# A change to a kernel

A Trainium2 kernel in Tile. Each change is traced through the code before it is run; then its result is given, and at the end why.

## The inputs

From the reference program:

~~~python
D_MODEL = 1024
BATCH = 1
SEQ = 2048
DEPTH = 1
CHUNK = 64
D_MIX = D_MODEL
EPS = 1e-6
NEG = -1e30
ATT_HEAD_DIM = 64
D_ATT = D_MIX // 4
ATT_HEADS = D_ATT // ATT_HEAD_DIM
ATT_LEFT_CHUNKS = 8
ATT_BAND = (ATT_LEFT_CHUNKS + 1) * CHUNK
MAX_REL = 128
N_REL = 2 * MAX_REL + 1
D_ML = D_MIX // 2
ML_HEADS = 4
ML_HEAD_DIM = D_ML // ML_HEADS
ML_CONV = 4
D_CONV = D_MIX - D_ATT - D_ML
CONV_WIDTH = 31
IN_SIZES = (D_ATT, D_ATT, D_ATT, D_ATT,
            D_ML, D_ML, D_ML, D_ML, D_ML,
            ML_HEADS, ML_HEADS,
            D_CONV, D_CONV, D_CONV)
D_IN = 4 * D_ATT + 5 * D_ML + 2 * ML_HEADS + 3 * D_CONV
kernel_name = "hybrid_chunk_attn_mlstm_conformer_conv"
_first_inputs = setup_inputs
_narrow_inputs = setup_inputs
~~~

The reference program's inputs, by name, type and shape:

~~~text
x: float32 [1, 2048, 1024]
norm_g: float32 [1, 1024]
w_in: float32 [1, 1024, 4360]
att_q_g: float32 [1, 64]
att_k_g: float32 [1, 64]
att_rel_bias: float32 [1, 4, 257]
ml_qk_conv_w: float32 [1, 4, 1024]
ml_qk_conv_b: float32 [1, 1024]
ml_b_i: float32 [1, 4]
ml_b_f: float32 [1, 4]
ml_out_g: float32 [1, 512]
cv_dw_w: float32 [1, 31, 256]
cv_dw_b: float32 [1, 256]
cv_ln_g: float32 [1, 256]
cv_ln_b: float32 [1, 256]
w_out: float32 [1, 1024, 1024]
~~~

## The kernel

This version passes the check below. Parts that the changes do not touch are left out, as marked.

~~~python
import collections
from contextlib import ExitStack
import concourse.bass as bass
import concourse.tile as tile
from concourse import mybir
from concourse.masks import make_identity
from concourse._compat import with_exitstack
F32 = mybir.dt.float32
F32R = mybir.dt.float32r
AF = mybir.ActivationFunctionType
ALU = mybir.AluOpType
AX = mybir.AxisListType
P = 128
S = 2048
D = 1024
TQ = 512
NQ = S // TQ
NB = TQ // P
KT = D // P
CS = 0.25 * 128.0 ** -0.5
# ... lines 21 to 31 stand in the diff
PLAN = ([("kv", TM, 8)] + [(f"c{a}{j}", CM, 2) for j in range(2) for a in "ba"]
# ... lines 33 to 42 stand in the diff
for _n, _k, _c in PLAN:
    PIECES[_n] = list(range(_at, _at + _c))
    _at += _c
NPIECE = _at
GATED = set(PIECES["qg"])
def order_of(q):
    return [f"out{i}" for i in range(8)] if q == NQ else (LATER if q else FIRST) + TAIL
LOG = None
@with_exitstack
def kernel_body(ctx: ExitStack, tc: tile.TileContext, x, xT, wp, wq, norm_g, qg, kg, bias, far,
                       mcw, mcb, gb, ml_g, cvw, cvb, ln_g, ln_b, out):
    nc = tc.nc
    PE, V, A, G = nc.tensor, nc.vector, nc.scalar, nc.gpsimd
    free = {"V": 0.0, "A": 0.0, "G": 0.0, "D": 0.0}
    wrote, read, grain = {}, {}, {}
    class Pool:
        def __init__(self, name, bufs, space=None):
            self.bufs, self.rings = bufs, {}
            self.pool = ctx.enter_context(tc.tile_pool(name=name, bufs=bufs, **({"space": space} if space else {})))
        def old(self, tag, bufs=None):
            ring = self.rings.get(tag, [])
            bufs = bufs or self.bufs
            return max([v for k, v in ends[ring[-bufs]].items()] + [0.0]) if len(ring) >= bufs else 0.0
        def tile(self, shape, dt, name, tag, bufs=None, cut=None, **k):
            t = self.pool.tile(shape, dt, name=name, tag=tag, **({"bufs": bufs} if bufs else {}), **k)
            n = t.tensor.name
            ends[n] = {"old": self.old(tag, bufs)}
            wrote[n, -1] = ends[n]["old"]
            if cut:
                grain[n] = cut
            self.rings.setdefault(tag, []).append(n)
            return t
    ends = collections.defaultdict(dict)
    const = Pool("const", 1)
    wpool = Pool("wpool", 2)
    dram = Pool("dram", 1, bass.MemoryType.DRAM)
    xpool = Pool("xpool", 2)
    io = Pool("io", 2)
    sl = Pool("sl", 2)
    sm = Pool("sm", 3)
    ps_mm = Pool("ps_mm", 2, bass.MemoryType.PSUM)
    ps_s = Pool("ps_s", 1, bass.MemoryType.PSUM)
    ps_t = Pool("ps_t", 2, bass.MemoryType.PSUM)
    ps_o = Pool("ps_o", 1, bass.MemoryType.PSUM)
    def ctile(shape, name, dt=F32):
# ... lines 88 to 102 stand in the diff
    mhalf = ctile([P, 16], "mhalf")
    G.memset(mhalf, -0.5)
    gx = ctile([P, KT], "gx")
# ... lines 106 to 120 left out
        dma(out=gqk, in_=qg.partition_broadcast(P))
        dma(out=kg_t, in_=kg.partition_broadcast(P))
        V.scalar_tensor_tensor(out=gqk, in0=gqk, scalar=0.125, in1=kg_t, op0=ALU.mult, op1=ALU.mult)
        dma(out=cvw_t, in_=cvw)
        V.tensor_scalar_mul(cvw_t, cvw_t, 0.5)
        dma(out=cvb_t, in_=cvb)
        dma(out=bias_t, in_=bias.rearrange("h p k -> p h k"))
        dma(out=far_t, in_=far.partition_broadcast(P))
        G.memset(bias_t[0:64, :, 192:256], NEG)
        dma(out=gb_t, in_=gb.partition_broadcast(P))
        dma(out=mcw_t, in_=mcw)
        dma(out=mcb_t, in_=mcb)
        dma(out=mlg, in_=ml_g)
        V.tensor_scalar_mul(mlg, mlg, 0.5)
        dma(out=lng, in_=ln_g)
        dma(out=lnb, in_=ln_b)
# ... lines 137 to 154 left out
    clk = {"t": 0.0, "tap": 0.0}
# ... lines 156 to 163 left out
        at = ap.offset % pitch
# ... lines 165 to 168 left out
    def busy(*aps):
        return max([max(read.get(k, 0.0), wrote.get(k, 0.0)) for ap in aps for k in keys(ap)]
                   + [wrote.get((ap.tensor.name, -1), 0.0) for ap in aps] + [0.0])
# ... lines 172 to 186 left out
    class Engine:
        def __init__(self, eng, key):
            self.eng, self.key = eng, key
        def __getattr__(self, name):
            fn = getattr(self.eng, name)
            def call(*a, **k):
                i = fn(*a, **k)
                aps = [v for v in a if isap(v)]
                out_ = [k["out"]] if "out" in k else aps[:1]
                aps = aps if "out" in k else aps[1:]
                acc = [k["accum_out"]] if isap(k.get("accum_out")) else []
# ... lines 198 to 217 left out
    V, A, G = Engine(V, "V"), Engine(A, "A"), Engine(G, "G")
    def dma(out, in_):
        start = max(clk["t"], rdy(in_), busy(out), free["D"])
        free["D"] = start + 4 * size(out) * out.shape[0] / 330e3
        was_read(in_, free["D"] + 1.0)
        was_written(out, free["D"] + 2.2)
        nc.sync.dma_start(out=out, in_=in_)
# ... lines 225 to 236 left out
    def mm(out_, lhsT, rhs, start, stop, share=1.0):
# ... lines 238 to 244 left out
    def spawn(gen, wait=0.0):
        c = {"g": gen, "r": clk["t"] + wait, "done": False}
        chains.append(c)
        return c
    def step(c):
        try:
            d = next(c["g"])
            c["r"] = clk["t"] + d if isinstance(d, (int, float)) else rdy(*d)
        except StopIteration:
            c["done"] = True
            chains.remove(c)
    def pace():
        while taps and free["V"] <= clk["t"] and clk["t"] - clk["tap"] >= TAP:
            clk["tap"] = clk["t"]
            fn, i = taps.pop(0)
            fn(i)
    def tick():
        for c in list(chains):
            if not c["done"] and c["r"] <= clk["t"]:
                step(c)
# ... lines 265 to 270 stand in the diff
                    if not c["done"]:
                        step(c)
                pace()
            else:
                t = min([c["r"] for c in chains] + ([until] if until is not None else []))
                if taps and free["V"] < t:
                    t = min(t, max(free["V"], clk["tap"] + TAP) + 0.01)
                stall(max(t, clk["t"] + 0.01), what)
                pace()
    def need(*aps, what=""):
        t = max([rdy(*aps)] + [wrote.get((ap.tensor.name, -1), 0.0) for ap in aps])
        if t > clk["t"]:
            wait_for(lambda: clk["t"] >= t, what or aps[0].tensor.name, t)
# ... lines 284 to 299 left out
    seq = [i for q, u in order for i in PIECES[u]]
# ... lines 301 to 303 left out
    st = {"raw": 0, "next": 0, "used": 0, "at": 0, "lag": 0}
    raws = {}
    late = []
    box = {}
    def cols(i):
        return 528 if i in GATED else 512
    ring = []
    def ring_free():
        return len(ring) < WB or ring[-WB]()
    def new_w(i, j):
        flat = wpool.tile([P, 1056], F32R, name=f"w_{i}", tag="w", bufs=WB)
# ... lines 315 to 331 stand in the diff
    def feeder():
        while st["next"] < len(seq):
            j = st["next"]
            i = seq[j]
            raw_fetch()
            while late and rdy(late[0][1]) <= clk["t"]:
                keep(*late.pop(0))
            if not ring_free():
                yield 0.1
            elif not fresh[j]:
# ... lines 342 to 345 left out
                dma(out=f(w), in_=f(kept[i]))
                ready[j] = w
                st["next"] += 1
            elif j not in raws or rdy(raws[j]) > clk["t"] or free["A"] > clk["t"] + 1.0:
                yield 0.1
            else:
                w = new_w(i, j)
                raw = raws.pop(j)
# ... lines 354 to 359 stand in the diff
    def spent(n=1):
        for _ in range(n):
            ready.pop(st["used"])
            st["used"] += 1
    def next_unit(name):
        q, u = order[st["at"]]
        assert u == name, (u, name)
        st["at"] += 1
        return u
    def piece(j):
        wait_for(lambda: j in ready, "piece")
        need(ready[j])
# ... lines 372 to 378 stand in the diff
        ps = ps_mm.tile([P, 512], F32, name=f"pmm_{u}", tag="mm")
# ... lines 380 to 387 stand in the diff
        n = 264 if gated else 512
        step_ = 2 if gated else 1
        j0 = st["used"]
        ps = ps_new(u)
        c = slice(b * P, (b + 1) * P)
        i = 0
        for k in range(KT):
            w = piece((st["used"] if b == NB - 1 else j0 + k // step_))
            w = w[:, :, (k % step_) * n:(k % step_ + 1) * n] if gated else w
            need(xt[:, :, k, c])
            for s_, m_ in PASS:
                mm(ps[:, 0:n], xt[:, s_, k, c], w[:, m_, :], i == 0, i == 3 * KT - 1)
# ... lines 400 to 404 left out
    def cm(xt, u, ks=None):
        next_unit(u)
        ps = ps_new(u)
        i = 0
        for k in range(KT):
            w = piece(st["used"]).rearrange("p a (k c) -> p a k c", k=4)
            if ks is not None:
                wait_for(lambda: k in ks, f"{u} k{k}")
            need(xt[:, :, k, :])
            for s_, m_ in PASS:
                mm(ps, w[:, s_, k % 4, :], xt[:, m_, k, :], i == 0, i == 3 * KT - 1)
                i += 1
                tick()
            if k % 4 == 3:
                spent()
        return ps
    def split_to(mt, k, src):
        A.copy(out=mt[:, 0, k, :], in_=src)
        yield (mt[:, 0, k, :],)
        V.tensor_tensor(out=mt[:, 1, k, :], in0=src, in1=f(mt[:, 0, k, :]), op=ALU.subtract)
    done = set()
    def x_first(xt):
        rs = sm.tile([P, NB], F32, name="xrs", tag="xrs", bufs=2)
        ss = sm.tile([P, 2 * NB], F32, name="xss", tag="xss", bufs=1)
        xs = [io.tile([P, D], F32, name="xs", tag="io", padded_shape=[P, 1056]) for _ in range(2)]
        big = io.tile([P, 2, D], F32, name="xbig", tag="og", bufs=1, cut=D)
        xs += [big[:, i, :] for i in range(2)]
        for b in range(NB):
# ... lines 433 to 439 stand in the diff
            t = xs[b]
            yield (t,)
# ... lines 442 to 454 stand in the diff
            for hk in range(2):
                yield from bank_wait()
                pt, pt_ = bank("pxt")
# ... lines 458 to 473 stand in the diff
            yield max(0.0, busy(big) - clk["t"])
            for i in range(2):
                dma(out=big[:, i, :], in_=x[q * TQ + (b + i) * P:q * TQ + (b + i + 1) * P, :])
            for i in range(2):
                t = big[:, i, :]
                while rdy(t) > clk["t"] or ps_s.old("s") > clk["t"]:
                    yield max(0.05, max(rdy(t), ps_s.old("s")) - clk["t"])
                dump = ps_s.tile([P, D], F32, name="pdump", tag="s")
                A.activation(out=dump, in_=t, func=AF.Square, accum_out=ss[:, b + i:b + i + 1])
        yield (ss,)
# ... lines 484 to 490 stand in the diff
        yield from bank_wait()
# ... lines 492 to 506 stand in the diff
                t = xk[k - 2]
                yield (t, rb)
                yield max(0.0, busy(xt[:, 0, k - 2, :]) - clk["t"])
# ... lines 510 to 544 stand in the diff
    def do_kv(q, xt):
        next_unit("kv")
        cs = []
        for b in range(NB):
# ... lines 549 to 558 stand in the diff
        yield from norm_heads(raw, "q")
# ... lines 560 to 583 stand in the diff
        pend = []
        items = []
        qc = None
        att = [spawn(scores(q, items, pend)), spawn(attend(q, pend, ao))]
# ... lines 588 to 593 stand in the diff
        qb = q * NB + b
        n = min(qb + 1, 5)
        r0 = (qb + 1 - n) % 8
# ... lines 597 to 604 left out
        pss = ps_s.tile([P, 1024], F32, name="pss", tag="s")
        o_ = off
        for (c_, w_) in pieces:
# ... lines 608 to 614 stand in the diff
        if n == 5:
            V.memset(pss[64:128, off:off + 64], NEG)
        if lo:
            nf = sm.tile([P, 1], F32, name="nf", tag="nf")
            V.tensor_tensor_reduce(out=pr[:, 0:lo], in0=pss[:, off:off + lo],
# ... lines 620 to 622 left out
        V.tensor_tensor_reduce(out=pr[:, lo:nk], in0=pss[:, off + lo:off + nk],
                               in1=bias_t[:, h, 256 - nk + lo:256],
                               scale=-1.0, scalar=first, op0=ALU.add, op1=ALU.min, accum_out=nm)
        return pr, nm, n, qb
    def scores(q, items, pend):
        for i in range(4 * NB):
            while not items or len(pend) >= DEPTH:
# ... lines 630 to 639 stand in the diff
            spawn(soft(entry, pr[:, 0:n * P], nm, li))
    def soft(entry, pr, nm, li):
        yield (nm, pr)
        A.activation(out=pr, in_=pr, func=AF.Exp, scale=-1.0, bias=nm, accum_out=li)
        yield (li, pr)
        V.reciprocal(out=li, in_=li)
        V.tensor_scalar(out=pr, in0=pr, scalar1=li, scalar2=None, op0=ALU.mult)
        entry["ok"] = True
    def attend(q, pend, ao):
        pair = []
        for i in range(4 * NB):
            while not pend or not pend[0]["ok"]:
                yield 0.15
            e = pend[0]
            pr, n, qb, b_, h_ = e["pr"], e["n"], e["qb"], e["b"], e["h"]
# ... lines 655 to 661 stand in the diff
                yield from bank_wait()
                pt, pt_ = bank("ptp")
                for t in range(a0, a1):
                    tp(pt[:, t - a0, :], pr[:, t * P:(t + 1) * P])
                if eng is A:
                    A.copy(out=pT[:, a0:a1, :], in_=pt[:, 0:a1 - a0, :])
                else:
# ... lines 669 to 674 stand in the diff
                for t in range(n):
                    for hh in range(2):
# ... lines 677 to 682 stand in the diff
    def do_v(q, xt, vt):
        next_unit("v")
        for b in range(NB):
            ps = tm(xt, "v", b)
            A.copy(out=vt[:, :, b, 0:128], in_=ps.rearrange("p (h c) -> p h c", h=4))
            ps_done(ps)
    def gates(q, gt, FR, dd, cols, dec):
        fr = gt[:, 4:8, :].rearrange("p h b -> p (h b)")
        z = sm.tile([P, 16], F32, name="gz_", tag="gz_", bufs=1)
        z2 = sm.tile([P, 16], F32, name="gz2", tag="gz2", bufs=1)
        pp = sm.tile([P, 16], F32, name="gpp", tag="gpp", bufs=1)
        V.tensor_scalar(out=z, in0=fr, scalar1=-1.0, scalar2=None, op0=ALU.mult)
        V.tensor_tensor(out=z, in0=z, in1=fr, op=ALU.min)
        A.activation(out=z, in_=z, func=AF.Exp)
        yield (z,)
        V.tensor_scalar(out=z2, in0=z, scalar1=2.0, scalar2=None, op0=ALU.add)
        V.reciprocal(out=z2, in_=z2)
        V.tensor_tensor(out=z, in0=z, in1=z2, op=ALU.mult)
        V.tensor_tensor(out=z2, in0=z, in1=z, op=ALU.mult)
        V.tensor_scalar(out=pp, in0=z2, scalar1=1.0 / 17, scalar2=None, op0=ALU.mult)
        for j in (15, 13, 11, 9, 7, 5, 3):
            V.scalar_tensor_tensor(out=pp, in0=pp, scalar=1.0 / j, in1=z2, op0=ALU.add, op1=ALU.mult)
        V.scalar_tensor_tensor(out=pp, in0=pp, scalar=1.0, in1=z, op0=ALU.add, op1=ALU.mult)
        V.tensor_scalar(out=z, in0=fr, scalar1=0.0, scalar2=None, op0=ALU.min)
# ... lines 707 to 717 stand in the diff
        V.tensor_tensor_scan(out=rb, data0=rf, data1=zrow, initial=0.0, op0=ALU.add, op1=ALU.add)
        V.tensor_tensor(out=rc, in0=rc, in1=rb, op=ALU.subtract)
        V.tensor_tensor_scan(out=rcm, data0=rc, data1=rc, initial=NEG, op0=ALU.max, op1=ALU.max)
        yield (rcm, rb)
        yield from bank_wait()
        pt, pt_ = bank("ptr")
        tp(pt[0:1, 0, 0:NR], rcm[:, 127:128], NR)
        tp(pt[0:1, 0, NR:2 * NR], rb[:, 127:128], NR)
        row = sm.tile([1, 5, NR], F32, name="row", tag="row", bufs=1)
        V.tensor_copy(out=row[:, 0:2, :], in_=pt[0:1, 0, 0:2 * NR].rearrange("p (a b) -> p a b", a=2))
# ... lines 728 to 735 left out
        V.tensor_copy(out=m0.rearrange("p (h b) -> p h b", h=4), in_=mst[:, :, 0:NB])
        nx = row[:, 4, :]
        V.tensor_tensor(out=nx, in0=row[:, 0, :], in1=m0, op=ALU.max)
        V.tensor_scalar(out=nx, in0=nx, scalar1=-1.0, scalar2=None, op0=ALU.mult)
        dr = row[:, 2, :]
        V.tensor_tensor(out=dr, in0=m0, in1=nx, op=ALU.add)
        A.activation(out=dr, in_=dr, func=AF.Exp)
        yield (row,)
        dma(out=dd, in_=dr)
        dma(out=dec, in_=dd[0, :].partition_broadcast(P))
        yield from bank_wait()
        pt, pt_ = bank("ptc")
        tp(pt[0:NR, 0, 0:1], m0, 1)
        tp(pt[0:NR, 0, 1:2], nx, 1)
# ... lines 750 to 756 stand in the diff
        A.activation(out=rf, in_=rc, func=AF.Exp, bias=col[:, 1:2])
        yield (R2,)
        dma(out=FR, in_=R2)
        V.tensor_tensor(out=rb, in0=R2[:, 0, :], in1=rb, op=ALU.subtract)
        A.activation(out=rb, in_=rb, func=AF.Exp)
        yield (R,)
        yield from bank_wait()
        pt, pt_ = bank("ptw")
        for i, r in enumerate((rc, rf, rb)):
# ... lines 766 to 771 stand in the diff
    def do_o(q, xt):
        next_unit("o")
        og = io.tile([P, NB, 512], F32, name="og", tag="og", bufs=1, cut=P)
        for b in range(NB):
            ps = tm(xt, "o", b)
            A.activation(out=og[:, b, :], in_=ps, func=AF.Tanh, scale=0.5)
            ps_done(ps)
# ... lines 779 to 788 stand in the diff
        for j in range(3):
            V.scalar_tensor_tensor(out=acc, in0=raw[:, j:j + 512], scalar=mcw_t[:, i, j:j + 1], in1=acc,
                                   op0=ALU.mult, op1=ALU.add)
        G.tensor_copy(out=mch[:, i, :], in_=raw[:, 512:515])
        yield (acc,)
# ... lines 794 to 806 stand in the diff
        yield (dt, cols)
        for b in range(NB):
            V.scalar_tensor_tensor(out=dt[:, b, :], in0=dt[:, b, :], scalar=cols[:, 0, h, b:b + 1],
# ... lines 810 to 816 stand in the diff
        yield (k2,)
        yield from bank_wait()
        pk, pk_ = bank("pk")
        for b in range(NB):
            tp(pk[:, b, :], k2[:, b * P:(b + 1) * P])
        V.tensor_tensor(out=kw, in0=pk, in1=cols[:, 1, h, :].unsqueeze(2).to_broadcast([P, NB, P]),
                        op=ALU.mult)
        shut(pk_)
        while "q2" not in hb or "og" not in box:
            yield 0.5
        q2 = hb["q2"]
        og = box["og"]
        yield (q2, dt, iw)
        yield from bank_wait()
        pS, pS_ = bank("pS")
        for b in range(NB):
            c = slice(b * P, (b + 1) * P)
            mm(pS[:, b, :], k2[:, c], q2[:, c], True, True)
        V.scalar_tensor_tensor(out=dt, in0=pS, scalar=CS, in1=dt, op0=ALU.mult, op1=ALU.mult)
# ... lines 836 to 842 stand in the diff
            c = slice(b * P, (b + 1) * P)
            vv = vt[:, h, b, :]
            yield (dt, iw, kw, cst[h])
            while ps_o.old("o") > clk["t"] or rdy(dt, iw, kw, cst[h]) > clk["t"]:
                yield max(0.05, max(ps_o.old("o"), rdy(dt, iw, kw, cst[h])) - clk["t"])
            pp = ps_o.tile([P, 2, 256], F32, name="pp", tag="o")
            pu, ph = pp[:, 0, :], pp[:, 1, :]
            mm(pu[:, 0:129], kw[:, b, :], vv, True, True)
            mm(ph[:, 0:129], dt[:, b, :], vv, True, False)
            mm(ph[:, 0:129], iw[:, c], cst[h], False, True)
            V.scalar_tensor_tensor(out=cst[h], in0=cst[h], scalar=dec[:, h * NB + b:h * NB + b + 1],
                                   in1=pu[:, 0:129], op0=ALU.mult, op1=ALU.add)
            rd = sm.tile([P, 1], F32, name="rd", tag="rd")
            em = cols[:, 2, h, b:b + 1]
            V.tensor_scalar(out=rd, in0=ph[:, 128:129], scalar1=-1.0, scalar2=em, op0=ALU.mult, op1=ALU.max)
            V.scalar_tensor_tensor(out=rd, in0=ph[:, 128:129], scalar=em, in1=rd, op0=ALU.max, op1=ALU.max)
            V.reciprocal(out=rd, in_=rd)
            hm = og[:, b, hs]
# ... lines 861 to 867 stand in the diff
        yield (rs,)
        for b in range(NB):
            A.activation(out=og[:, b, hs], in_=og[:, b, hs], func=AF.Copy, scale=rs[:, b:b + 1])
        hb["want"] = True
        while ("z", h) not in box:
            yield 0.3
        yield (og[:, :, hs],)
        yield from bank_wait()
        pt, pt_ = bank("pto")
        for b in range(NB):
            tp(pt[:, b, :], og[:, b, hs])
        gz = box.pop(("z", h))
        V.scalar_tensor_tensor(out=gz, in0=pt.rearrange("p a b -> p (a b)"), scalar=mlg[:, h:h + 1], in1=gz,
                               op0=ALU.mult, op1=ALU.mult)
        shut(pt_)
# ... lines 883 to 904 stand in the diff
        ua = io.tile([P, 1056], F32, name="cvu", tag="io", cut=544)
        u = ua[:, 0:544]
        acc = ua[:, 544:1056]
# ... lines 908 to 913 stand in the diff
            A.activation(out=acc, in_=u[:, CW - 1:CW + 511], func=AF.Identity, scale=cvw_t[:, j, CW - 1:CW],
                         bias=cvb_t[:, j:j + 1])
            yield (acc,)
            taps.extend([(tap, i) for i in range(CW - 1)])
            box["taps", j] = True
        def tap(i):
            V.scalar_tensor_tensor(out=acc, in0=u[:, i:i + 512], scalar=cvw_t[:, j, i:i + 1], in1=acc,
                                   op0=ALU.mult, op1=ALU.add)
        spawn(first())
        return acc, u
    def ln_chain(convs, mt):
        while taps or not box.get(("taps", 1)) or not box.get(("taps", 0)):
# ... lines 926 to 931 left out
        for b in range(NB):
            yield from bank_wait()
# ... lines 934 to 942 left out
            rs = sm.tile([P, 1], F32, name="brs", tag="brs")
# ... lines 944 to 948 left out
        for j in range(2):
            while ("cz", j) not in box:
                yield 0.3
            yield (y[0], y[1])
            yield from bank_wait()
# ... lines 954 to 958 left out
            A.activation(out=t, in_=pt, func=AF.Tanh, scale=lng[:, j:j + 1], bias=lnb[:, j:j + 1])
            A.activation(out=u, in_=pt, func=AF.Identity, scale=lng[:, j:j + 1], bias=lnb[:, j:j + 1])
# ... lines 961 to 972 stand in the diff
        ps_done(ps)
        box[key] = t
    def att_gate(g, ps, ao):
# ... lines 976 to 1000 stand in the diff
    init_state()
    xks = None
    lnc = None
    for q in range(NQ):
        convs, heads, att, kdeps, gc = [], [], [], [], None
# ... lines 1006 to 1012 stand in the diff
                kdeps = do_kv(q, xt)
            elif u[:2] == "cb":
                if lnc:
                    wait_for(lambda: lnc["done"])
                convs.append(do_conv(q, xt, int(u[2]), xks))
            elif u == "qg":
                gt = sm.tile([P, 8, NB], F32, name="gt", tag="gt", bufs=1)
                ao = io.tile([P, 2, TQ], F32, name="ao", tag="ao", bufs=1)
                att = do_qg(q, xt, gt, ao, kdeps)
                cols_ = sm.tile([P, 3, 4, NB], F32, name="cols", tag="cols", bufs=2)
                dec = sm.tile([P, 4 * NB], F32, name="dec", tag="dec", bufs=2)
                FR = dram.tile([4 * NB, 2, P], F32, name="fr", tag="fr", bufs=2)
                dd = dram.tile([1, 4 * NB], F32, name="dd", tag="dd", bufs=2)
                gc = spawn(gates(q, gt, FR, dd, cols_, dec))
            elif u == "v":
                vt = io.tile([P, 4, NB, 129], F32, name="vt", tag="vt", bufs=1)
                G.memset(vt.rearrange("p h b c -> p (h b) c")[:, :, 128:129], 1.0)
                do_v(q, xt, vt)
            elif u == "o":
                if "stat" in box:
                    st_ = box.pop("stat")
                    wait_for(lambda: st_["done"], "stat")
                box["og"] = do_o(q, xt)
            elif u[:2] == "mk":
                h = int(u[2])
                if h == 0:
                    box["mT"] = (xtile(f"mT_{q}"), q, set())
                heads.append(do_head(q, xt, h, vt, gc, cols_, dec, FR, heads[-1] if heads else None))
                if h == 3:
                    lnc = spawn(ln_chain(convs, box["mT"]))
            elif u[0] == "z":
                hb = heads[int(u[1])]
                wait_for(lambda: "want" in hb, u)
                step(spawn(gate(cm(xt, u), "gz", ("z", int(u[1])))))
            elif u[:2] == "cz":
                step(spawn(gate(cm(xt, u), "cz", (u[:2], int(u[2])))))
            elif u[:2] == "az":
# ... lines 1050 to 1062 stand in the diff
def _columns():
    import numpy as np
    o = np.cumsum([0, 256, 256, 256, 256, 512, 512, 512, 512, 512, 4, 4, 256, 256, 256])
    aq, ak, av, az, mq, mk, mv, mo, mz, mi, mf, ca, cb, cz = (int(v) for v in o[:14])
    r = np.arange
    c = {"kv": r(ak, ak + 512), "qg": np.concatenate([r(aq, aq + 256), r(mi, mi + 8)]), "v": r(mv, mv + 512),
         "o": r(mo, mo + 512)}
    for h in range(4):
        for n, b in (("mk", mk), ("mq", mq), ("z", mz)):
            c[f"{n}{h}"] = r(b + P * h, b + P * h + P)
    for j in range(2):
        for n, b in (("cb", cb), ("ca", ca), ("cz", cz), ("az", az)):
            c[f"{n}{j}"] = r(b + P * j, b + P * j + P)
    return c
def kernel(**inputs):
# ... lines 1078 to 1087 left out
    wp = np.zeros((NPIECE, P, 512), np.float32)
    for n, kind, _ in PLAN:
        w = w_out[:, :, P * int(n[3:]):P * int(n[3:]) + P] if n.startswith("out") else w_in[:, :, sel[n]]
        if n == "qg":
            wq = w.reshape(4, 2, P, 264).transpose(0, 2, 1, 3).reshape(4, P, 528)
# ... lines 1093 to 1118 left out
    for name, a in arrays.items():
        a = np.ascontiguousarray(a)
        feed[f"in_{name}"] = a
        args.append(nc.dram_tensor(f"in_{name}", a.shape, _mybir.dt.from_np(a.dtype),
                                   kind="ExternalInput").ap())
    args.append(nc.dram_tensor("out_0", (D, S), F32, kind="ExternalOutput").ap())
# ... lines 1125 to 1128 left out
~~~

## The check

Each version is built for the chip and then run in the instruction-level simulator with its race detector on. The run must end, and the outputs must be finite and agree with the reference within bounds. A version can fail by a data race, a semaphore race, a deadlock, NaN or inf, wrong values, a read of memory that it has not written, or a refusal by the build. The simulator fills memory that was never written with NaN and refuses most reads of bytes that still belong to an earlier tile. Tile gives a tile its slot at its first write; tiles of one tag take their slots in the order in which the code first writes them, while other ready work may be reordered; a deadlock over slots is found when the kernel is built.

## Change 1, to the kernel above

~~~diff
--- before.py
+++ after.py
@@ -21,11 +21,11 @@
 EPS = 1e-6
 NEG = -1e30
 CW = 31
-WB = 12
-LAG = 5
-XB, HB, AB, MB = 5, 4, 2, 1
-PTB, QSB, PRB = 2, 1, 3
+WB = 10
+LAG = 4
 DEPTH = 3
+SLOTS = {"X": (5, 512), "W": (4, 528), "H": (5, 512), "A": (2, 512), "M": (1, 516), "Q": (1, 768), "B": (2, 256), "R": (3, 640),
+         "T": (2, 640)}
 TAP = 1.2
 SEM = 0.12
 TM, CM = "tm", "cm"
@@ -33,10 +33,10 @@
         + [("qg", TM, 4), ("v", TM, 8), ("o", TM, 8)]
         + [(f"{n}{h}", CM, 2) for n in ("mk", "mq", "z") for h in range(4)]
         + [(f"{n}{j}", CM, 2) for n in ("az", "cz") for j in range(2)] + [(f"out{i}", CM, 2) for i in range(8)])
-FIRST = ["kv", "cb0", "ca0", "cb1", "ca1", "qg", "v", "o"]
-LATER = ["out0", "out1", "out2", "cb0", "ca0", "out3", "kv", "out4", "cb1", "ca1", "qg", "out5", "v", "out6", "o",
-         "out7"]
-TAIL = ["mk0", "mq0", "mk1", "mq1", "z0", "mk2", "mq2", "z1", "mk3", "mq3", "z2", "az0", "az1", "z3", "cz0", "cz1"]
+FIRST = ["kv", "cb0", "ca0", "cb1", "ca1", "qg", "v", "mk0", "mq0", "o", "mk1", "mq1"]
+LATER = ["out0", "out1", "out2", "cb0", "ca0", "out3", "kv", "out4", "cb1", "ca1", "qg", "out5", "v", "mk0", "mq0", "o",
+         "out6", "mk1", "mq1", "out7"]
+TAIL = ["z0", "mk2", "mq2", "z1", "mk3", "mq3", "z2", "az0", "az1", "z3", "cz0", "cz1"]
 KIND = {n: k for n, k, _ in PLAN}
 PIECES = {}
 _at = 0
@@ -88,15 +88,35 @@
         return const.tile(shape, dt, name=name, tag=name)
     def f(ap):
         return ap.bitcast(F32)
-    def slot(name, n, dt=F32, tag="H"):
-        return sl.tile([P, n], dt, name=name, tag=tag, bufs={"X": XB, "H": HB, "A": AB, "M": MB}[tag],
-                       padded_shape=[P, 516 if tag == "M" else 512])
+    in_use = {t: [] for t in SLOTS}
+    def can(tag):
+        u = in_use[tag]
+        return len(u) < SLOTS[tag][0] or u[-SLOTS[tag][0]] is None
+    def slot(name, n, dt=F32, tag="X"):
+        assert can(tag), (name, tag)
+        bufs, words = SLOTS[tag]
+        t = sl.tile([P, n], dt, name=name, tag=tag, bufs=bufs, padded_shape=[P, words])
+        in_use[tag].append(t.tensor.name)
+        return t
+    def drop(*aps):
+        for ap in aps:
+            for u in in_use.values():
+                if ap.tensor.name in u:
+                    u[u.index(ap.tensor.name)] = None
+    def take(name, n, dt=F32, tag="X"):
+        while not can(tag):
+            yield 0.1
+        return slot(name, n, dt, tag)
+    def grab(name, n, dt=F32, tag="X"):
+        wait_for(lambda: can(tag), f"slot {name}")
+        return slot(name, n, dt, tag)
     def xtile(name):
         return xpool.tile([P, 2, KT, TQ], F32R, name=name, tag="xT", cut=TQ)
     ident_0 = slot("ident_0", P)
     make_identity(nc, ident_0)
     ident_r = ctile([P, P], "ident_r", F32R)
     V.tensor_copy(out=ident_r, in_=ident_0)
+    drop(ident_0)
     ident = f(ident_r)
     ones = ctile([P, P], "ones")
     G.memset(ones, 1.0)
@@ -265,6 +285,7 @@
         pace()
     def wait_for(cond, what="", until=None):
         while not cond():
+            assert clk["t"] < 4000.0, what
             run = [c for c in chains if c["r"] <= clk["t"]]
             if run:
                 for c in run:
@@ -315,17 +336,15 @@
         ring.append(lambda: j < st["used"] and (not fresh[j] or i in kept))
         return flat[:, 0:2 * cols(i)].rearrange("p (a c) -> p a c", a=2)
     def raw_fetch():
-        while st["raw"] < min(len(seq), st["next"] + st["lag"]) and ring_free():
+        while st["raw"] < min(len(seq), st["next"] + st["lag"]):
             j = st["raw"]
             if fresh[j]:
-                flat = wpool.tile([P, 1056], F32, name=f"rw_{j}", tag="w", bufs=WB, cut=528)
-                ring.append(lambda: st["next"] > j + 1)
-                for a in range(2):
-                    i = seq[j + a]
-                    raw = flat[:, a * 528:a * 528 + cols(i)]
-                    dma(out=raw, in_=wq[i - PIECES["qg"][0]] if i in GATED else wp[i])
-                    raws[j + a] = raw
-            st["raw"] += 2
+                if not can("W"):
+                    return
+                i = seq[j]
+                raws[j] = slot(f"rw_{j}", cols(i), tag="W")
+                dma(out=raws[j], in_=wq[i - PIECES["qg"][0]] if i in GATED else wp[i])
+            st["raw"] += 1
     def keep(i, w):
         kept[i] = dram.tile([P, 2, cols(i)], F32R, name=f"wk_{i}", tag=f"wk_{i}")
         dma(out=f(kept[i]), in_=f(w))
@@ -354,6 +373,7 @@
                 (V.tensor_copy if j < 8 and j % 2 else A.copy)(out=w[:, 0], in_=raw)
                 (V if j < 8 and j % 2 == 0 else G).tensor_tensor(out=w[:, 1], in0=raw, in1=f(w[:, 0]),
                                                                  op=ALU.subtract)
+                drop(raw)
                 ready[j] = w
                 late.append((i, w))
                 st["next"] += 1
@@ -372,7 +392,7 @@
         return ready[j]
     held = []
     def ps_new(u):
-        wait_for(lambda: len(held) < 2, f"evac before {u}")
+        wait_for(lambda: len(held) < 2 or held[-2] is None, f"evac before {u}")
         t = ps_mm.old("mm")
         if t > clk["t"]:
             wait_for(lambda: clk["t"] >= t, f"evac before {u}", t)
@@ -380,8 +400,7 @@
         held.append(ps.tensor.name)
         return ps
     def ps_done(ps):
-        assert held[0] == ps.tensor.name
-        held.pop(0)
+        held[held.index(ps.tensor.name)] = None
     PASS = ((0, 0), (0, 1), (1, 0))
     def tm(xt, u, b):
         gated = u == "qg"
@@ -433,7 +452,7 @@
             dma(out=xs[b], in_=x[b * P:(b + 1) * P, :])
             if b == 0:
                 dma(out=gx, in_=norm_g)
-            st["lag"] = (4, 6, 8, 8)[b]
+            st["lag"] = (2, 3, 4, 4)[b]
             raw_fetch()
         st["lag"] = LAG
         for b in range(NB):
@@ -442,13 +461,15 @@
             dump = ps_s.tile([P, D], F32, name="pdump", tag="s")
             A.activation(out=dump[:, 0:512], in_=t[:, 0:512], func=AF.Square, scale=1.0 / 32,
                          accum_out=ss[:, 2 * b:2 * b + 1])
-            V.scalar_tensor_tensor(out=slot("xsq", 512), in0=t[:, 512:D], scalar=1.0 / D, in1=t[:, 512:D],
+            sq = yield from take("xsq", 512)
+            drop(sq)
+            V.scalar_tensor_tensor(out=sq, in0=t[:, 512:D], scalar=1.0 / D, in1=t[:, 512:D],
                                    op0=ALU.mult, op1=ALU.mult, accum_out=ss[:, 2 * b + 1:2 * b + 2])
             G.tensor_scalar(out=rs[:, b:b + 1], in0=ss[:, 2 * b:2 * b + 1], scalar1=ss[:, 2 * b + 1:2 * b + 2],
                             scalar2=EPS, op0=ALU.add, op1=ALU.add)
             G.tensor_tensor(out=rs[:, b:b + 1], in0=rs[:, b:b + 1], in1=mhalf[:, 0:1], op=ALU.pow)
             yield (rs,)
-            dg = slot("dg", 512, tag="X")[:, 0:P]
+            dg = yield from take("dg", P)
             A.activation(out=dg, in_=ident, func=AF.Copy, scale=rs[:, b:b + 1])
             yield (dg,)
             c = slice(b * P, (b + 1) * P)
@@ -458,16 +479,21 @@
                 for k in range(4):
                     mm(pt[:, k, :], t[:, (4 * hk + k) * P:(4 * hk + k + 1) * P], dg, True, True)
                 ks = slice(4 * hk, 4 * hk + 4)
-                xb = slot("xb", 512, tag="X").rearrange("p (a b) -> p a b", a=4)
+                xb = (yield from take("xb", 512)).rearrange("p (a b) -> p a b", a=4)
                 V.tensor_tensor(out=xb, in0=pt, in1=gx[:, ks].unsqueeze(2).to_broadcast([P, 4, P]), op=ALU.mult)
                 shut(pt_)
                 A.copy(out=xt[:, 0, ks, c], in_=xb)
                 V.tensor_tensor(out=xt[:, 1, ks, c], in0=xb, in1=f(xt[:, 0, ks, c]), op=ALU.subtract)
+                drop(xb)
+            drop(dg)
             done.add((0, b))
             if b == 1:
                 yield 0.1
                 load_consts()
-    def x_stat(q, rs):
+    def x_stat(q, rs, heads):
+        while not all(hb["c"]["done"] for hb in heads):
+            yield 0.3
+        box.pop("og", None)
         ss = sm.tile([P, NB], F32, name="xss4", tag="xss4", bufs=1)
         big = io.tile([P, 2, D], F32, name="xbig", tag="og", bufs=1, cut=D)
         for b in range(0, NB, 2):
@@ -484,7 +510,7 @@
         rsqrt(rs, ss, 1.0 / D, EPS, NB)
         done.add(("rs", q))
     def x_next(q, xt, rs, lnc, ks):
-        dg = slot("dg", 512, tag="A").rearrange("p (a b) -> p a b", a=4)
+        dg = (yield from take("dg", 512, tag="A")).rearrange("p (a b) -> p a b", a=4)
         for i in range(NB):
             A.activation(out=dg[:, i, :], in_=ident, func=AF.Copy, scale=rs[:, i:i + 1])
         yield (dg,)
@@ -492,15 +518,14 @@
         pr, pr_ = bank("prs")
         for b in range(NB):
             mm(pr[:, b, :], ones, dg[:, b, :], True, True)
-        rb = slot("rb", 512, tag="A")
+        rb = yield from take("rb", 512, tag="A")
         A.copy(out=rb, in_=pr.rearrange("p a b -> p (a b)"))
         shut(pr_)
+        drop(dg)
         xk = []
         for k in range(KT + 2):
             if k < KT:
-                while k > 2 and not lnc["done"]:
-                    yield 0.2
-                xk.append(slot("xk", 512, tag="X"))
+                xk.append((yield from take("xk", 512)))
                 yield max(0.0, busy(xk[-1]) - clk["t"])
                 dma(out=xk[-1], in_=xT[k * P:(k + 1) * P, q * TQ:(q + 1) * TQ])
             if k > 1:
@@ -510,35 +535,40 @@
                 V.scalar_tensor_tensor(out=t, in0=t, scalar=gx[:, k - 2:k - 1], in1=rb, op0=ALU.mult, op1=ALU.mult)
                 yield (t,)
                 yield from split_to(xt, k - 2, t)
+                drop(t)
                 ks.add(k - 2)
+        drop(rb)
     def norm_heads(raw, name):
-        sq = slot(name + "s", 256, tag="X")
+        sq = yield from take(name + "s", 256)
         A.activation(out=sq, in_=raw, func=AF.Square)
         yield (sq,)
         ss = sm.tile([P, 4], F32, name=name + "ss", tag="ass")
         V.tensor_reduce(out=ss, in_=sq.rearrange("p (h d) -> p h d", d=64), axis=AX.X, op=ALU.add)
+        drop(sq)
         rs = sm.tile([P, 4], F32, name=name + "rs", tag="ars")
         rsqrt(rs, ss, 1.0 / 64, EPS, 4)
         yield (rs,)
         n3 = raw.rearrange("p (h d) -> p h d", d=64)
         V.tensor_tensor(out=n3, in0=n3, in1=rs.unsqueeze(2).to_broadcast([P, 4, 64]), op=ALU.mult)
     def k_chain(q, b, ps):
-        raw = sl.tile([P, 256], F32, name="kr", tag="qkr")
+        raw = yield from take("kr", 256, tag="B")
         A.copy(out=raw, in_=ps[:, 0:256])
         A.copy(out=vR[:, (q * NB + b) % 8, :], in_=ps[:, 256:512])
         ps_done(ps)
         yield from norm_heads(raw, "k")
         n3 = raw.rearrange("p (h d) -> p h d", d=64)
         yield (raw,)
-        stk = slot("kstk", 512, F32R, "X").rearrange("p (a b) -> p a b", a=4)
+        stk = (yield from take("kstk", 512, F32R)).rearrange("p (a b) -> p a b", a=4)
         A.copy(out=stk[:, :, 0:64], in_=n3)
         yield (stk,)
         V.tensor_tensor(out=stk[:, :, 64:128], in0=n3, in1=f(stk[:, :, 0:64]), op=ALU.subtract)
+        drop(raw)
         yield (stk,)
         yield from bank_wait()
         pt, pt_ = bank("ptk", F32R)
         for h in range(4):
             tp(pt[:, h, :], stk[:, h, :])
+        drop(stk)
         pos = (q * NB + b) % 8
         A.copy(out=kT[:, :, pos * P:(pos + 1) * P], in_=pt)
         shut(pt_)
@@ -549,10 +579,11 @@
             if not q:
                 wait_for(lambda: (q, b) in done, f"x{b}")
             cs.append(spawn(k_chain(q, b, tm(xt, "kv", b))))
+            step(cs[-1])
             tick()
         return cs
     def q_chain(q, b, ps, gt, items, deps):
-        raw = sl.tile([P, 256], F32, name="qr", tag="qkr")
+        raw = yield from take("qr", 256, tag="B")
         A.copy(out=raw, in_=ps[:, 0:256])
         V.tensor_tensor(out=gt[:, :, b], in0=ps[:, 256:264], in1=gb_t, op=ALU.add)
         ps_done(ps)
@@ -560,24 +591,26 @@
         n3 = raw.rearrange("p (h d) -> p h d", d=64)
         V.tensor_tensor(out=n3, in0=n3, in1=gqk.unsqueeze(1).to_broadcast([P, 4, 64]), op=ALU.mult)
         yield (raw,)
-        stk = sl.tile([P, 4, 192], F32R, name="qstk", tag="qstk", bufs=QSB)
+        stk = (yield from take("qstk", 768, F32R, "Q")).rearrange("p (a b) -> p a b", a=4)
         A.copy(out=stk[:, :, 0:64], in_=n3)
         yield (stk,)
         V.tensor_tensor(out=stk[:, :, 64:128], in0=n3, in1=f(stk[:, :, 0:64]), op=ALU.subtract)
         V.tensor_copy(out=stk[:, :, 128:192], in_=f(stk[:, :, 0:64]))
+        drop(raw)
         yield (stk,)
         while not all(c["done"] for c in deps) or len(items) > 5:
             yield 0.3
         qT = []
         for v_ in range(2):
+            t = (yield from take(f"qT{v_}", 512, F32R)).rearrange("p (a b) -> p a b", a=4)
             yield from bank_wait()
-            t = slot(f"qT{v_}", 512, F32R, "X").rearrange("p (a b) -> p a b", a=4)
             pt, pt_ = bank("ptq", F32R)
             for h in range(4):
                 tp(pt[:, h, :], stk[:, h, 64 * v_:64 * v_ + P])
             A.copy(out=t, in_=pt)
             shut(pt_)
             qT.append(t)
+        drop(stk)
         items.extend([(b, h, qT) for h in range(4)])
     def do_qg(q, xt, gt, ao, kdeps):
         next_unit("qg")
@@ -588,6 +621,7 @@
         for b in range(NB):
             ps = tm(xt, "qg", b)
             qc = spawn(q_chain(q, b, ps, gt, items, list(kdeps) + ([qc] if qc else [])))
+            step(qc)
             tick()
         return att
     def att_s(q, b, h, qT):
@@ -608,7 +642,7 @@
             for v_ in range(2):
                 mm(pss[:, o_:o_ + w_], qT[v_][:, h, :], kT[:, h, c_:c_ + w_], v_ == 0, v_ == 1)
             o_ += w_
-        pr = sl.tile([P, 640], F32, name="pr", tag="pr", bufs=PRB)
+        pr = slot("pr", 640, tag="R")
         nm = sm.tile([P, 1], F32, name="nm", tag="nm")
         lo = max(0, nk - 256)
         first = -NEG
@@ -630,10 +664,12 @@
                 yield 0.2
             b, h, qT = items[0]
             yield (qT[0], qT[1])
-            while ps_s.old("s") > clk["t"]:
+            while ps_s.old("s") > clk["t"] or not can("R"):
                 yield max(0.05, ps_s.old("s") - clk["t"])
             items.pop(0)
             pr, nm, n, qb = att_s(q, b, h, qT)
+            if h == 3:
+                drop(*qT)
             li = sm.tile([P, 1], F32, name="li", tag="li", bufs=4)
             entry = {"pr": pr, "n": n, "qb": qb, "b": b, "h": h, "ok": False}
             pend.append(entry)
@@ -655,7 +691,7 @@
             if h_ == 0:
                 po_ = ps_o.tile([P, 2, P], F32, name="po", tag="po")
             yield (pr,)
-            pT = sl.tile([P, 5, P], F32, name="pT", tag="pT", bufs=PTB)
+            pT = (yield from take("pT", 640, tag="T")).rearrange("p (a b) -> p a b", a=5)
             for (a0, a1, eng) in ((0, min(n, 3), A), (3, n, V)):
                 if a1 <= a0:
                     continue
@@ -669,6 +705,7 @@
                     V.tensor_copy(out=pT[:, a0:a1, :], in_=pt[:, 0:a1 - a0, :])
                 shut(pt_)
             pend.pop(0)
+            drop(pr)
             pair.append(pT)
             if h_ % 2:
                 yield (pair[0], pair[1])
@@ -677,6 +714,7 @@
                         c = (h_ - 1 + hh) * 64
                         mm(po_[64 * hh:64 * hh + 64, h_ // 2, :], vR[:, (qb + 1 - n + t) % 8, c:c + 64],
                            pair[hh][:, t, :], t == 0, t == n - 1, share=0.5)
+                drop(*pair)
                 pair.clear()
             if h_ == 3:
                 A.copy(out=ao[:, :, b_ * P:(b_ + 1) * P], in_=po_)
@@ -707,11 +745,13 @@
         V.scalar_tensor_tensor(out=fr, in0=pp, scalar=-2.0, in1=z, op0=ALU.mult, op1=ALU.add)
         NR = 4 * NB
         yield (fr,)
+        R_ = yield from take("R", 512)
+        R2_ = yield from take("R2", 256)
         yield from bank_wait()
         pt, pt_ = bank("ptg")
         tp(pt[0:NR, 0, :], gt[:, 0:4, :].rearrange("p h b -> p (h b)"))
         tp(pt[0:NR, 1, :], fr)
-        R = sm.tile([NR, 4, P], F32, name="R", tag="R", bufs=1)
+        R = R_[0:NR, :].rearrange("p (a b) -> p a b", a=4)
         V.tensor_copy(out=R[:, 0:2, :], in_=pt[0:NR, 0:2, :])
         shut(pt_)
         rc, rf, rb, rcm = (R[:, i, :] for i in range(4))
@@ -750,7 +790,7 @@
         col = sm.tile([NR, 2], F32, name="col", tag="col", bufs=1)
         V.tensor_copy(out=col, in_=pt[0:NR, 0, 0:2])
         shut(pt_)
-        R2 = sm.tile([NR, 2, P], F32, name="R2", tag="R2", bufs=1)
+        R2 = R2_[0:NR, :].rearrange("p (a b) -> p a b", a=2)
         V.tensor_scalar(out=R2[:, 0, :], in0=rcm, scalar1=col[:, 0:1], scalar2=-1.0,
                         op0=ALU.max, op1=ALU.mult)
         A.activation(out=R2[:, 1, :], in_=R2[:, 0, :], func=AF.Exp, bias=col[:, 0:1])
@@ -766,6 +806,7 @@
             tp(pt[:, 0, i * NR:(i + 1) * NR], r, NR)
         V.tensor_copy(out=cols, in_=pt[:, 0, 0:3 * NR].rearrange("p (a h b) -> p a h b", a=3, h=4))
         shut(pt_)
+        drop(R_, R2_)
     def plus_one(t):
         yield (t,)
         V.tensor_scalar(out=t, in0=t, scalar1=1.0, scalar2=None, op0=ALU.add)
@@ -779,10 +820,10 @@
             spawn(plus_one(og[:, b, :]))
         return og
     def conv_silu(ps, i, hb, key):
-        raw = slot("mraw", 516, tag="M")
+        raw = yield from take("mraw", 516, tag="M")
         G.tensor_copy(out=raw[:, 0:3], in_=mch[:, i, :])
         A.copy(out=raw[:, 3:515], in_=ps)
-        acc = slot("macc", 512, tag="A")
+        acc = yield from take("macc", 512, tag="A")
         A.activation(out=acc, in_=ps, func=AF.Identity, scale=mcw_t[:, i, 3:4], bias=mcb_t[:, i:i + 1])
         ps_done(ps)
         yield (raw, acc)
@@ -794,13 +835,15 @@
         A.activation(out=raw[:, 0:512], in_=acc, func=AF.Tanh, scale=0.5)
         yield (raw,)
         V.scalar_tensor_tensor(out=acc, in0=raw[:, 0:512], scalar=1.0, in1=acc, op0=ALU.add, op1=ALU.mult)
+        drop(raw)
         hb[key] = acc
     def head_chain(q, h, hb, vt, gc, cols, dec, FR, before):
-        while not gc["done"] or before and "free" not in before:
-            yield 0.5
+        while not gc["done"] or before and "dt" not in before:
+            yield 0.3
         yield (FR,)
-        iw = slot("iw", TQ)
-        dt = slot("dt", TQ).rearrange("p (a b) -> p a b", a=4)
+        iw = yield from take("iw", TQ, tag="H")
+        dt = (yield from take("dt", TQ, tag="H")).rearrange("p (a b) -> p a b", a=4)
+        hb["dt"] = True
         yield max(0.0, busy(iw, dt) - clk["t"])
         for v_, t in ((0, dt), (1, iw.rearrange("p (a b) -> p a b", a=4))):
             dma(out=t, in_=FR[h * NB:(h + 1) * NB, v_, :].partition_broadcast(P))
@@ -810,7 +853,7 @@
                                    in1=mask, op0=ALU.add, op1=ALU.min)
         yield (dt,)
         A.activation(out=dt, in_=dt, func=AF.Exp)
-        kw = slot("kw", TQ).rearrange("p (a b) -> p a b", a=4)
+        kw = (yield from take("kw", TQ, tag="H")).rearrange("p (a b) -> p a b", a=4)
         while "k2" not in hb:
             yield 0.5
         k2 = hb["k2"]
@@ -836,7 +879,7 @@
         shut(pS_)
         V.scalar_tensor_tensor(out=iw, in0=q2, scalar=CS, in1=iw, op0=ALU.mult, op1=ALU.mult)
         ss = sm.tile([P, NB], F32, name="mss", tag="mss")
-        hb["taken"] = True
+        drop(k2, q2)
         mt = box["mT"]
         hs = slice(h * P, (h + 1) * P)
         for b in range(NB):
@@ -861,7 +904,7 @@
             V.scalar_tensor_tensor(out=hm, in0=ph[:, 0:128], scalar=rd, in1=hm, op0=ALU.mult, op1=ALU.mult)
             yield (hm,)
             A.activation(out=kw[:, b, :], in_=hm, func=AF.Square, accum_out=ss[:, b:b + 1])
-        hb["free"] = True
+        drop(iw, dt, kw)
         rs = sm.tile([P, NB], F32, name="mrs", tag="mrs")
         yield (ss,)
         rsqrt(rs, ss, 1.0 / P, 4.0 * EPS, NB)
@@ -883,22 +926,17 @@
         yield (gz,)
         k = h if h < 3 else 5
         yield from split_to(mt[0], k, gz)
+        drop(gz)
         mt[2].add(k)
     def do_head(q, xt, h, vt, gc, cols, dec, FR, before):
         hb = {}
         hb["c"] = spawn(head_chain(q, h, hb, vt, gc, cols, dec, FR, before))
-        ps = cm(xt, f"mk{h}")
-        if before:
-            wait_for(lambda: "taken" in before, "k slot")
-        a = spawn(conv_silu(ps, 4 + h, hb, "k2"))
-        step(a)
-        ps = cm(xt, f"mq{h}")
-        wait_for(lambda: a["done"], "q slot")
-        step(spawn(conv_silu(ps, h, hb, "q2")))
+        step(spawn(conv_silu(cm(xt, f"mk{h}"), 4 + h, hb, "k2")))
+        step(spawn(conv_silu(cm(xt, f"mq{h}"), h, hb, "q2")))
         return hb
     def do_conv(q, xt, j, ks=None):
         pb = cm(xt, f"cb{j}", ks)
-        t = slot("cvt", 512, tag="X")
+        t = grab("cvt", 512)
         A.activation(out=t, in_=pb, func=AF.Tanh, scale=0.5)
         ps_done(pb)
         pa = cm(xt, f"ca{j}")
@@ -908,6 +946,7 @@
         G.tensor_copy(out=u[:, 0:CW - 1], in_=cvh[:, j, :])
         V.scalar_tensor_tensor(out=u[:, CW - 1:CW + 511], in0=t, scalar=1.0, in1=pa, op0=ALU.add, op1=ALU.mult)
         ps_done(pa)
+        drop(t)
         def first():
             yield (u,)
             G.tensor_copy(out=cvh[:, j, :], in_=u[:, 512:512 + CW - 1])
@@ -961,12 +1000,14 @@
             shut(pt_)
             yield (t, u)
             V.scalar_tensor_tensor(out=t, in0=t, scalar=1.0, in1=u, op0=ALU.add, op1=ALU.mult)
-            V.scalar_tensor_tensor(out=t, in0=t, scalar=0.5, in1=box.pop(("cz", j)), op0=ALU.mult, op1=ALU.mult)
+            cz = box.pop(("cz", j))
+            V.scalar_tensor_tensor(out=t, in0=t, scalar=0.5, in1=cz, op0=ALU.mult, op1=ALU.mult)
+            drop(cz)
             yield (t,)
             yield from split_to(mt[0], 6 + j, t)
             mt[2].add(6 + j)
     def gate(ps, name, key):
-        t = slot(name, 512, tag="X")
+        t = yield from take(name, 512)
         A.activation(out=t, in_=ps, func=AF.Tanh, scale=0.5)
         yield (t,)
         V.scalar_tensor_tensor(out=t, in0=t, scalar=1.0, in1=ps, op0=ALU.add, op1=ALU.mult)
@@ -976,25 +1017,32 @@
         yield from gate(ps, "az", ("az", g))
         t = box.pop(("az", g))
         V.scalar_tensor_tensor(out=ao[:, g, :], in0=t, scalar=0.5, in1=ao[:, g, :], op0=ALU.mult, op1=ALU.mult)
+        drop(t)
         yield (ao,)
         mt = box["mT"]
         yield from split_to(mt[0], 3 + g, ao[:, g, :])
         mt[2].add(3 + g)
-    def finish(i, ps, xr, q):
+    def finish(i, ps, q):
+        while ("xr", q, i) not in box:
+            yield 0.1
+        xr = box.pop(("xr", q, i))
+        yield (xr,)
         V.tensor_tensor(out=xr, in0=ps, in1=xr, op=ALU.add)
         ps_done(ps)
         yield (xr,)
         dma(out=out[i * P:(i + 1) * P, q * TQ:(q + 1) * TQ], in_=xr)
+        drop(xr)
     def out_unit(i):
-        if i + 1 < KT:
-            fetch_x(i + 1)
+        fetch_x(i)
         ps = cm(box["mt"][0], f"out{i}", box["mt"][2])
-        step(spawn(finish(i, ps, box["xr"].pop(0), box["mt"][1])))
+        step(spawn(finish(i, ps, box["mt"][1])))
     def fetch_x(i):
-        q = box["mt"][1]
-        xr = slot("xr", 512)
+        spawn(fetching(i, box["mt"][1]))
+    def fetching(i, q):
+        xr = yield from take("xr", 512)
+        yield max(0.0, busy(xr) - clk["t"])
         dma(out=xr, in_=xT[i * P:(i + 1) * P, q * TQ:(q + 1) * TQ])
-        box.setdefault("xr", []).append(xr)
+        box["xr", q, i] = xr
     xt = xtile("xT_0")
     spawn(x_first(xt))
     spawn(feeder())
@@ -1006,7 +1054,7 @@
         for u in order_of(q):
             if u == "cb0" and q + 1 < NQ:
                 nrs = sm.tile([P, NB], F32, name="xrs", tag="xrs", bufs=2)
-                box["stat"] = spawn(x_stat(q + 1, nrs))
+                box["stat"] = spawn(x_stat(q + 1, nrs, box.get("heads", [])))
             if u.startswith("out"):
                 out_unit(int(u[3:]))
             elif u == "kv":
@@ -1050,13 +1098,12 @@
                 if u == "az0":
                     wait_for(lambda: all(c["done"] for c in att), "attention")
                 step(spawn(att_gate(int(u[2]), cm(xt, u), ao)))
-        wait_for(lambda: all("free" in hb for hb in heads), "heads")
         box["mt"] = box["mT"]
+        box["heads"] = heads
         if q + 1 < NQ:
             xt = xtile(f"xT_{q + 1}")
             xks = set()
             spawn(x_next(q + 1, xt, nrs, lnc, xks))
-        fetch_x(0)
     for u in order_of(NQ):
         out_unit(int(u[3:]))
     wait_for(lambda: not chains, "end")
~~~

### Trace

1. The hunks, in order.
- Constants: `WB` 12 to 10, `LAG` 5 to 4, and a `SLOTS` table giving X, W, H, A, M, Q, B, R, T.
- Unit order: `mk0`, `mq0` move in front of `o`; `mk1`, `mq1` leave `TAIL`.
- `slot`, `can`, `drop`, `take`, `grab`: counted slots in pool `sl`. `ident_0` moves to X.
- `wait_for`: a clock assertion. `raw_fetch`: raw pieces move from tag `w` to W. The feeder gains `drop(raw)`.
- `held`: released in any order; two `ps_mm` buffers.
- `x_first`, `x_next`: takes and drops. `x_stat` waits for the old heads and pops `box["og"]`.
- k, q, scores, attend: tags B, Q, R, T, X.
- `gates`: `R`, `R2` move from `sm` to X.
- `conv_silu`, `head_chain`, `do_head`: takes; `"dt"` replaces `"free"` as the gate between heads.
- `do_conv`, `ln_chain`, `att_gate`: drops; `gate`: a take. `finish`, `fetch_x`: `xr` passes through `box["xr", q, i]`.
- Main loop: passes heads to `x_stat`; the wait on `"free"` goes.

2. Space, in fp32 words per partition. Growth is 4*528 = 2112 for W and 512 for the fifth H slot, 2624 in all. Two fewer weight buffers give back 2*1056 = 2112, and the `sm` tiles R and R2 give back 512 + 256 = 768, so 2880 in all. B, Q, R and T keep 2x256, 1x768, 3x640 and 2x640. The net is 256 words (1 KiB) less. This closes on the sums.

3. Can a counted slot be reused too early? `can` allows a new tile only when `u[-bufs] is None`, so at most `bufs` tiles are live. `drop(sq)` stands before the write of `sq`, but no yield lies between them, so no other chain can take in that gap. `drop(dg)` in `x_next` follows the matmuls that read it. `drop(k2, q2)` follows the `iw` product, the last read of `q2`. Tile orders the engine accesses themselves. Closed for these.

4. H slots: can two heads starve each other? Head 0 takes iw0, dt0; head 1 may take iw1, dt1 once `"dt"` is set; then kw0 makes five. kw1 needs iw0 dropped. If head 2 took iw2 and dt2 first, kw1 would need iw1, and that would be a Python deadlock. Head 2 is spawned at `mk2`, after `z0`, and `z0` waits on `"want" in hb`, set after `drop(iw, dt, kw)` plus the `rsqrt` yields. Head 1 polls every 0.1 for kw1 in that interval if it has reached that line. Then iw2 replaces dt0, and dt2 waits for head 1. No certain cycle.

5. H slots between chunks: head 0 of the next chunk has `before` None. `out0` reads k = 5 of `mt`, added only after head 3's `split_to`, so all four heads are past their H use before the next `mk0`. Closed.

6. `mT`: `mT_{q+1}` is now created at `mk0`, before `out6` and `out7` read `mT_q` in the same ring of two. Does it take the slot first? A slot is given at first write. The first writes are `split_to` calls of head 0 (needs `z0`), `az` or the conv chain, whose first `split_to` needs `cz0`; all come after `out7`. `out_unit` reads `box["mt"]`, which changes only at the chunk's end. Closed.

7. `og`: with `mk0`, `mq0` in front of `o`, who supplies `og` to head 0? The head does `while "q2" not in hb or "og" not in box: yield 0.5`, then `og = box["og"]`. The key must be absent until `box["og"] = do_o(q, xt)` returns. Only `x_stat` removes it: `box.pop("og", None)`.
- q = 0: the key never existed. Head 0 waits for `do_o`. Good.
- q = 1: `x_stat(2, ...)` is spawned at `cb0`, waits for chunk 0's heads, pops. `out0` cannot finish before those heads wrote `mt`, so the pop comes well before `mq0`. Good.
- q = 2: the same with `x_stat(3, ...)`.
- q = 3: the spawn stands under `if u == "cb0" and q + 1 < NQ`, and 4 < 4 is false. No `x_stat` runs and nothing pops. `box["og"]` still holds the tile of q = 2.

8. Does head 0 of q = 3 look before `do_o` returns? `do_o` issues 4 blocks x 8 k x 3 passes = 96 matmuls of 512 columns; at the isolated warm spacing of about 0.216 us in the Trainium skill's TensorE page that is about 20 us. Its key is assigned only at the end. `q2` is ready after the `mq0` convolution: a copy, three V taps and a tanh, a few microseconds into `o`. The other condition is `gc["done"]`. `gates` is spawned after `qg`, and `out5` (24 matmuls), `v` (96), `mk0` (24) and `mq0` (24) pass first, about 36 us before `o` starts. The chain has three DMAs and short ops. It very probably ends before `o` does, but its exact clock is in omitted lines. So head 0 most likely binds the old `og`.

9. What follows from the binding? Head 0 issues `V.scalar_tensor_tensor(out=hm, ..., in1=hm)`, the Square, the scaling and `tp(pt[:, b, :], og[:, b, hs])` on chunk 2's tile. The new `og` has the same tag with `bufs=1`. `do_o` writes it at block 0 through `A.activation(out=og[:, b, :], ...)`. That first write needs the old tile's slot, and the old tile is released only after its last accessor, now head 0's transposes.

10. Can the scheduler move head 0 ahead and escape? Head 0's own recurrence does not read the new `og`. The last old access is the `"pto"` transpose, issued after `("z", 0)` is in `box`, so after `mk1`, `mq1`, `z0`. Before it in code order comes head 1's `"pk"` bank, since `k2` of head 1 is made right after `mk1`. That `k2` comes from a `ps_mm` tile written after the four tiles of `o`. `ps_mm` has two buffers; blocks 0 and 1 of `o` cannot be evacuated, because their tanh writes wait for the `og` slot. So `mk1` gets no `ps_mm` slot, `pk` of head 1 is not first written, and a later bank of the same tag is not first written either. The body of `bank` is left out, so one shared tag is read from `Pool("ps_t", 2, ...)` and `bank_wait`, not proved. The ring is: new `og` waits for old `og`, old `og` for `pto`, `pto` for `pk`, `pk` for `mk1`, `mk1` for the evacuation of `o`, which writes new `og`. If some order escaped it, head 0 would multiply by chunk 2's finished values, not the output gate, and the last 512 columns would be wrong.

11. Remaining places. `held[-2] is None` with two buffers leaves at most one live tile before a new one, which is sound. `xr` is keyed by q and i and `finish` waits for the key; sound. z3, cz0, cz1 and two `xk` can fill X, but z3 and cz leave through `head_chain` and `ln_chain`, which take no X slot afterwards. R and R2 slices start at partition 0, legal for V and A.

12. Ranking. The stale `box["og"]` in the last chunk is the one fault met, with timing as its only condition. It first shows as a slot cycle when the kernel is built; wrong values are the second possibility. The forecast is a deadlock over the single `og` slot at q = 3.

Verdict before the run: it deadlocks (chance of passing: 17 in 100).

### Result

The version deadlocked.

~~~text
DeadlockException: Deadlock detected!
Tile w_38_10153 (needed by I-10154, InstDMACopy from kernel.py::244) is waiting for a slot of tag 'w' of pool 'wpool' (bufs=10); all of that tag's slots are held by w_28_9593, w_29_9598, w_30_9604, w_31_9615, w_32_9631, w_33_9653, w_34_9730, w_35_9806, w_80_9827, w_81_9867.
Tile mraw_10340 (needed by I-10341, InstTensorCopy from kernel.py::213) is waiting for a slot of tag 'M' of pool 'sl' (bufs=1); all of that tag's slots are held by mraw_10294.
Tile og_9864 (needed by I-9967, InstActivation from kernel.py::213) is waiting for a slot of tag 'og' (without tag= or offset=, a tile's tag is its name) of pool 'io' (bufs=1); all of that tag's slots are held by og_7148.
Tile pmm_o_10054 (needed by I-10055, InstMatmult from kernel.py::260) is waiting for a slot of tag 'mm' of pool 'ps_mm' (bufs=2); all of that tag's slots are held by pmm_o_9865, pmm_o_9968.
If the tiles on a line above must be live at the same time, raise bufs= for their tag or give some of them another tag.
  line 1172, in kernel: with _tile.TileContext(nc) as tc:
~~~

## Trying a fix

Steps 7 to 10 found this fault. In the message `og_9864`, first written by I-9967, waits for chunk 2's `og_7148`, which head 0 had bound; `pmm_o_10054` waits behind `pmm_o_9865` and `pmm_o_9968`. The `w` and `M` lines follow. Clearing the key at `mk0` covers every chunk.

~~~diff
--- before.py
+++ after.py
@@ -1085,4 +1085,5 @@
                 h = int(u[2])
                 if h == 0:
+                    box.pop("og", None)
                     box["mT"] = (xtile(f"mT_{q}"), q, set())
                 heads.append(do_head(q, xt, h, vt, gc, cols_, dec, FR, heads[-1] if heads else None))
~~~

The key is now absent in every chunk when head 0 is spawned, so `"og" not in box` holds it until `do_o` returns. The old heads are done by then, since `out0` needs all their parts of `mT`. No tile or space is added. Chunk 3 then follows the order of chunks 1 and 2, which built. The remaining risk is a race or a wrong value in the simulator, which the deadlock hid. Chance of passing: 77 in 100.

The patched version read memory that it had not written, or went out of bounds.

~~~text
RuntimeError: Attempt to read data for sbuf tensor gt_737 (id: 131) accessed memory that's partially uninitialized
~~~

### A second try, on top of the first

The first try removed the slot cycle: the build now ends, and a fault it hid shows. `gt_737` is the first chunk's `gt`, written one block at a time by four `q_chain`s. Change 1 put `raw = yield from take("qr", 256, tag="B")` in front of that write. B has two slots, which k chains share; a q chain keeps one until it has the single Q slot, whose holder waits for `deps`. A later block can thus stop in `take`, while `do_qg` returns and `gates` is spawned. Its first `V.tensor_scalar` reads `fr`, all blocks of `gt[:, 4:8, :]`, without a wait, so a block's read precedes its write in code order. The write needs only `ps` and `gb_t`; placed before the take it is issued by `step(qc)`, inside `do_qg`. Other printed readers wait for a key, `deps` or `done`.

~~~diff
--- before.py
+++ after.py
@@ -584,7 +584,7 @@
         return cs
     def q_chain(q, b, ps, gt, items, deps):
+        V.tensor_tensor(out=gt[:, :, b], in0=ps[:, 256:264], in1=gb_t, op=ALU.add)
         raw = yield from take("qr", 256, tag="B")
         A.copy(out=raw, in_=ps[:, 0:256])
-        V.tensor_tensor(out=gt[:, :, b], in0=ps[:, 256:264], in1=gb_t, op=ALU.add)
         ps_done(ps)
         yield from norm_heads(raw, "q")
~~~

Each of the four blocks of `gt` is now written in code before `do_qg` returns, hence before `gates` exists, in every chunk. `ps_done` still follows both reads of `ps`, and no space is added. The modelled clock shifts a little, so polls for the one Q slot could fall in another order and stall a later block's `deps`. A further fault behind this early read is also possible. Chance of passing: 77 in 100.

The patched version passed the check.

The run confirms that the build ends and the check passes with both patches; it was not run on a chip. Both cure their faults for the check and take back no line of the change. The first hunk alone gave the uninitialized read; the second was not run without the first. A wait in `gates` for four `gt` writes should also do. "Chunk 3 then follows the order of chunks 1 and 2" is not exact: chunk 3 spawns no `x_stat`. Nothing printed orders the blocks polling for the one Q slot.

## Why change 1 failed

Rule, from the code: a chain that polls `box` must find no entry of the previous chunk. Before the change, `do_o` replaced the `og` key before any head was spawned, so an entry left by the previous chunk did no harm.

The second fault has its own rule: a read must stand after its write in code order, because Tile cannot tie it to a write issued later. Before the change, `q_chain` wrote `gt` with no yield in front of it, and was spawned ahead of `gates`.

That the old tile's last reader, the `pto` transpose, closes the ring through head 1's `pk` stays likely, since `bank` is left out.

On a chip. The build stops while the instructions are being ordered, so no program exists and nothing reaches a chip.

The trace in hindsight. Step 7 decided it: at q = 3 "nothing pops". Steps 9 and 10 gave the ring, and the message shows its `og` and `mm` links as traced. The space change is 2880 - 2624 = 256 words.

Step 8 rested on `gates` timing in left-out lines; the held tile, and the build that ends once the key is popped, bear out its likely reading. Step 10 assumed one shared tag in `ps_t`; the message prints no such tile, so this stays likely. Its wrong-value alternative was not run, and it did not mention that the `w` ring and `M` also filled.

Steps 11 and 12 passed over the read of `gt`, so "the one fault met" was not the only one. The deadlock hid it until the first try ran, and the patched version passes with the write of `gt` in front of the take.

To carry over. When units are reordered so that a chain polls a shared key before its producer has run, check for every chunk, the last included, who removes the previous chunk's entry before the poll, or that the key names the chunk, as `box["xr", q, i]` does. If the entry is a tile with `bufs=1`, follow what its late readers wait for. When a yield is put in front of a write, check that each reader in another chain waits until that write has been issued.
